# A change to a kernel

A Trainium2 kernel in Tile. Each change is traced through the code before it is run; then its result is given, and at the end why.

## The inputs

From the reference program:

~~~python
D_MODEL = 1024
BATCH = 1
SEQ = 1024
DEPTH = 1
CHUNK = 64
CONV_DIM = D_MODEL // 2
CONV_WIDTH = 31
N_HEADS = 8
HEAD_DIM = 64
ATT_DIM = N_HEADS * HEAD_DIM
QBLOCK = 128
D_FF = ((8 * D_MODEL + 3 * 256 - 1) // (3 * 256)) * 256
EPS = 1e-6
IN_COLS = 2 * CONV_DIM + 3 * ATT_DIM + 2 * D_MODEL
kernel_name = "hybrid_conformer_conv_stickbreaking_block"
_drawn_inputs = setup_inputs
def setup_inputs(seed: int = 0) -> dict:
    key = jax.random.key(seed)
    ks = jax.random.split(key, 20)
    f32 = jnp.float32
    def w(k, shape, fan_in):
        return jax.random.normal(k, shape, f32) * (fan_in ** -0.5)
    def gain(k, n):
        return 1.0 + 0.05 * jax.random.normal(k, (n,), f32)
    def bias(k, n):
        return 0.02 * jax.random.normal(k, (n,), f32)
    return {
        'x': jax.random.normal(ks[0], (BATCH, SEQ, D_MODEL), f32),
        'norm_mix_pre': gain(ks[1], D_MODEL),
        'w_in': w(ks[2], (D_MODEL, IN_COLS), D_MODEL),
        'conv_dw_w': w(ks[3], (CONV_WIDTH, CONV_DIM), CONV_WIDTH),
        'conv_dw_b': bias(ks[4], CONV_DIM),
        'conv_ln_g': gain(ks[5], CONV_DIM),
        'conv_ln_b': bias(ks[6], CONV_DIM),
        'w_conv_branch': w(ks[7], (CONV_DIM, D_MODEL), CONV_DIM),
        'b_conv_branch': bias(ks[8], D_MODEL),
        'w_att_branch': w(ks[9], (ATT_DIM, D_MODEL), ATT_DIM),
        'w_out': w(ks[10], (D_MODEL, D_MODEL), D_MODEL),
        'norm_mix_post': gain(ks[11], D_MODEL),
        'norm_ffn_pre': gain(ks[12], D_MODEL),
        'w_ffn_up': w(ks[13], (D_MODEL, 2 * D_FF), D_MODEL),
        'w_ffn_down': w(ks[14], (D_FF, D_MODEL), D_FF),
        'norm_ffn_post': gain(ks[15], D_MODEL),
    }
def setup_inputs(seed=0):
    import zlib
    import numpy as np
    out = dict(_drawn_inputs(seed))
    spreads = {}
    factors = {'conv_ln_b': 4.867, 'b_conv_branch': 3.19}
    for name, (base, spread) in spreads.items():
        noise = np.random.default_rng([zlib.crc32(name.encode()), seed]).standard_normal(out[name].shape)
        drawn = base * np.exp(spread * noise) if base else spread * noise
        out[name] = __import__('jax').numpy.asarray(drawn.astype(out[name].dtype))
    for name, factor in factors.items():
        out[name] = (out[name] * factor).astype(out[name].dtype)
    return out
~~~

## The kernel

This version passes the check below. Parts that the changes do not touch are left out, as marked.

~~~python
from contextlib import ExitStack
import concourse.bass as bass
import concourse.tile as tile
from concourse import mybir
from concourse._compat import with_exitstack
F32 = mybir.dt.float32
F32R = mybir.dt.float32r
BF16 = mybir.dt.bfloat16
AF = mybir.ActivationFunctionType
ALU = mybir.AluOpType
PSUM = bass.MemoryType.PSUM
DRAM = bass.MemoryType.DRAM
P = 128
S = 1024
D = 1024
NT = S // P
NK = D // P
HALF = 512
CONV_W = 31
NCB = 4
# ... lines 21 to 27 stand in the diff
QSCALE = 0.125
ROOT = 1.0 / 32.0
VG, VF, VLG, VLB, VDB, VBB = 0, 8, 16, 20, 24, 28
NVEC = 36
@with_exitstack
def layer_kernel(ctx, tc, x, vecs, dww, gains, ident_d, mask_d, wv, wi, wbr, wo, wu, wd, out):
    nc = tc.nc
    PE, V, A, G, SP = nc.tensor, nc.vector, nc.scalar, nc.gpsimd, nc.sync
    def pool(name, bufs=1, **kw):
        return tc.tile_pool(name=name, bufs=bufs, reuse_waits="tile", **kw)
    const = ctx.enter_context(pool("const"))
    smp = ctx.enter_context(pool("smp"))
    wst = ctx.enter_context(pool("wst"))
    big_ctx = ExitStack()
    big = big_ctx.enter_context(pool("big"))
    work_ctx = ExitStack()
    work = work_ctx.enter_context(pool("work"))
    drp = ctx.enter_context(tc.tile_pool(name="drp", bufs=1, space=DRAM))
    x1d = drp.tile([S, D], F32, name="x1d")
# ... lines 47 to 51 left out
    hH = big.tile([P, NK, S], F32R, name="hH")
    hL = big.tile([P, NK, S], F32R, name="hL")
    def load_w(src, pl=None, bufs=2, n=1024, sub=None):
        pl = pl or wst
        raw = wst.tile([P, 1024], F32, name="wraw", tag="wraw", bufs=2)[:, 0:n]
        SP.dma_start(out=raw, in_=src)
        wh = pl.tile([P, n], F32R, name="wh", tag="wh", bufs=bufs)
        wl = pl.tile([P, n], F32R, name="wl", tag="wl", bufs=bufs)
        A.activation(out=wh, in_=raw, func=AF.Copy)
        (sub or G).tensor_tensor(out=wl, in0=raw, in1=wh.bitcast(F32), op=ALU.subtract)
        return wh, wl
    def mm3(ps, steps, first=True, last=True):
        n = len(steps)
        for j, (lh, ll, rh, rl) in enumerate(steps):
            PE.matmul(ps, lhsT=lh, rhs=rh, start=(first and j == 0), stop=False)
            PE.matmul(ps, lhsT=lh, rhs=rl, start=False, stop=False)
        for j, (lh, ll, rh, rl) in enumerate(steps):
            PE.matmul(ps, lhsT=ll, rhs=rh, start=False, stop=(last and j == n - 1))
    def dense_T(w, c, ps, rhs=None, nk=NK):
        wh, wl = w
        cs = slice(c * HALF, (c + 1) * HALF)
        steps = []
# ... lines 74 to 78 left out
    def w4(nm):
        return work.tile([P, S + 32], F32, name=nm, tag="w4", bufs=3)
    def small(nm, n=1):
# ... lines 82 to 89 left out
        G.tensor_tensor(out=r, in0=v, in1=mhalf if n == 1 else mhalf.broadcast_to([P, n]), op=ALU.pow)
        return r
    def transpose_split(psp, tag, src, tb):
        for half in range(2):
            tp = psp.tile([P, 4, P], F32, name="tp", tag=tag)
# ... lines 95 to 108 left out
    def v_block(ws, tb):
        ps = psd.tile([P, HALF], F32, name="psv", tag="d")
        steps = []
        for k in range(NK):
            wh, wl = ws[k // 4]
# ... lines 114 to 121 left out
        src = ps[:, 0:256].rearrange("p (h d) -> p h d", d=64)
        A.activation(out=v[:, :, 0:64], in_=src, func=AF.Copy)
        V.tensor_tensor(out=v[:, :, 64:128], in0=src, in1=v[:, :, 0:64].bitcast(F32), op=ALU.subtract)
        return v
    vts = []
    with pool("prep") as pp:
# ... lines 128 to 133 left out
        def fetch(tb):
            xts[tb] = w4("xt")[:, 0:D]
            for cs in parts_of(tb):
                SP.dma_start(out=xts[tb][:, cs], in_=x[tb * P:(tb + 1) * P, cs])
            if tb == 0:
                SP.dma_start(out=ident, in_=ident_d)
                SP.dma_start(out=gpre, in_=gains[0:1, :].broadcast_to([P, D]))
        def pre(tb):
            if tb > 1:
                fetch(tb)
            xt = xts[tb]
            parts = parts_of(tb)
            junk = pp.tile([P, D], BF16, name="junk", tag="junk", bufs=1)
            sst = small("sst", 2)
# ... lines 148 to 156 left out
        wvt.append(load_w(wv[0, 0], pp, sub=V))
        pre(1)
        wvt.append(load_w(wv[0, 1], pp, sub=V))
        for tb in range(1, NT):
            if tb + 1 < NT:
                pre(tb + 1)
            transpose_split(psz, "z", xts[tb], tb)
            vts.append(v_block(wvt, tb - 1))
        vts.append(v_block(wvt, NT - 1))
    SP.dma_start(out=mask, in_=mask_d)
    SP.dma_start(out=vec, in_=vecs)
    SP.dma_start(out=dw, in_=dww)
    ap_ = att_ctx.enter_context(pool("attp"))
    att_raw = [arp.tile([P, S], F32, name=f"ar{p}", tag="ar", bufs=4) for p in range(4)]
    qfix = []
    for n in range(2):
        q = ap_.tile([P, HALF + 4], F32, name=f"qf{n}", tag=f"qf{n}")
        G.memset(q[:, HALF:HALF + 1], 1.0)
        qfix.append(q)
    qturn = [0]
    def k_tiles():
        return [ap_.tile([P, S], F32R, name="kst", tag="kq", bufs=6) for _ in range(2)]
    def k_chunk(w, ks, c):
        cs = slice(c * HALF, (c + 1) * HALF)
        ps = psd.tile([P, HALF], F32, name="psk", tag="d")
        dense_T(w, c, ps)
        for par in range(2):
            t = ks[par]
            r = slice(par * 64, par * 64 + 64)
            o = slice(64 - par * 64, 128 - par * 64)
            A.activation(out=t[r, cs], in_=ps[r, :], func=AF.Copy)
            V.tensor_tensor(out=t[o, cs], in0=ps[r, :], in1=t[r, cs].bitcast(F32), op=ALU.subtract)
    def q_tiles():
        return [ap_.tile([P, S], F32R, name="qh", tag="kq", bufs=6) for _ in range(2)], ap_.tile([P, S], F32R, name="ql", tag="ql", bufs=2)
    def q_chunk(w, qs, c):
        cs = slice(c * HALF, (c + 1) * HALF)
        ps = psd.tile([P, HALF], F32, name="psq", tag="d")
        dense_T(w, c, ps)
        qh, ql = qs
        for par in range(2):
            th = qh[par]
            r = slice(par * 64, par * 64 + 64)
# ... lines 199 to 205 stand in the diff
        r = slice(par * 64, par * 64 + 64)
        ts_ = slice(i * P, (i + 1) * P)
        nn = max(n, 256)
# ... lines 209 to 215 stand in the diff
        q = qfix[qturn[0] % len(qfix)]
        qturn[0] += 1
        R = ap_.tile([P, HALF + 8], F32, name="R", tag="R", bufs=RBUFS)
        A.activation(out=q[:, 0:n], in_=z[:, 0:n], func=AF.Sigmoid, scale=-1.0)
        A.activation(out=sg[:, 0:n], in_=z[:, 0:n], func=AF.Sigmoid)
        if diag:
            d = q[:, 0:n][:, ::-1]
            V.tensor_tensor_scan(out=R[:, 3:3 + n][:, ::-1], data0=d, data1=d, initial=1.0, op0=ALU.mult, op1=ALU.bypass)
            G.memset(R[:, 3 + n:4 + n], 0.0)
            V.tensor_tensor(out=R[:, 4:3 + n], in0=sg[:, 0:n - 1], in1=R[:, 4:3 + n], op=ALU.mult)
        else:
            d = q[:, 1:n + 1][:, ::-1]
            V.tensor_tensor_scan(out=R[:, 4:4 + n][:, ::-1], data0=d, data1=d, initial=carry, op0=ALU.mult, op1=ALU.bypass)
            G.tensor_tensor(out=R[:, 4:4 + n], in0=sg[:, 0:n], in1=R[:, 4:4 + n], op=ALU.mult)
        return R
    def rows_of(h, m, qk):
        rows = []
        for ii in range(2):
            i = 2 * m + ii
            n_all = (i + 1) * P
            if n_all > HALF:
                r1 = chunk(h % 2, qk, i, 1, n_all - HALF, True, None)
                r0 = chunk(h % 2, qk, i, 0, HALF, False, r1[:, 3:4])
                rows.append((r0, r1))
            else:
                rows.append((chunk(h % 2, qk, i, 0, n_all, True, None), None))
# ... lines 242 to 246 left out
    def av_step(h, m, b, aH, aL, vt):
# ... lines 248 to 251 left out
        for jj in range(2):
            j = 2 * b + jj
            PE.matmul(av, lhsT=vt[j][:, hh, :], rhs=aH[:, jj, :], start=(j == 0), stop=False)
            PE.matmul(av, lhsT=vt[j][:, hh, :], rhs=aL[:, jj, :], start=False, stop=(j == 2 * m + 1))
        if m % 2 == 1 and b == m:
            cs = slice((m // 2) * HALF, (m // 2 + 1) * HALF)
            o = slice((h % 2) * 64, (h % 2) * 64 + 64)
            tmp = ap_.tile([64, HALF], F32, name="avt", tag="avt", bufs=1)
            A.activation(out=tmp, in_=avs[0][64:128, :], func=AF.Copy)
            dst = att_raw[h // 2][o, cs].rearrange("p (u i q) -> p u i q", i=2, q=P)
            for ii in range(2):
                V.tensor_tensor(out=dst[:, :, ii, :], in0=halves(avs[0][0:64, :])[:, :, 1 - ii, :], in1=halves(tmp)[:, :, 1 - ii, :], op=ALU.add)
# ... lines 264 to 266 left out
    def weigh(h, m, rows, vt, mid=None):
        for b in range(m + 1):
            tp = pst.tile([P, 2, 2, P], F32, name="tpa", tag="tp")
            n = 3 if b == m else 4
            for jj in range(2):
                j = 2 * b + jj
                for ii in range(2):
                    if jj == 0 or ii == 1 or b < m:
                        src = rows[ii][j // 4]
                        o = 4 + (j % 4) * P
                        PE.transpose(out=tp[:, jj, 1 - ii, :], in_=src[:, o:o + P], identity=ident)
            aH = ap_.tile([P, 2, 256], F32R, name="aH", tag="aH", bufs=ABUFS)
            aL = ap_.tile([P, 2, 256], F32R, name="aL", tag="aL", bufs=ABUFS)
            flat = [t.rearrange("p a b -> p (a b)") for t in (aH, aL)]
            tpf = tp.rearrange("p a b c -> p (a b c)")[:, 0:n * P]
            A.activation(out=flat[0][:, 0:n * P], in_=tpf, func=AF.Copy)
            V.tensor_tensor(out=flat[1][:, 0:n * P], in0=tpf, in1=flat[0][:, 0:n * P].bitcast(F32), op=ALU.subtract)
            if n == 3:
                for t in flat:
                    G.memset(t[:, n * P:4 * P].bitcast(F32), 0.0)
            pend.append((h, m, b, aH, aL, vt))
            drain(1)
            if mid and b == 1:
                mid()
    fills = {}
    def at(idx, fn, *args):
        fills.setdefault(idx, []).append((fn, args))
    wts, pairs = {}, {}
    def load_pair(pr, what):
        wts[what] = load_w(wi[(12 if what == "k" else 8) + pr])
        if what == "k":
# ... lines 298 to 304 stand in the diff
        wts[f"v{kk}"] = load_w(wv[1, kk])
    def v2_block(tb):
        vts2.append(v_block([wts["v0"], wts["v1"]], tb))
    us = []
    def load_glu(cb, what):
        wts[what] = load_w(wi[{"g": 4, "a": 0, "t": 28}[what] + cb])
        if what == "g":
            u = w4("u")
            G.memset(u[:, 0:CONV_W - 1], 0.0)
            us.append(u)
    def glu_chunk(cb, what, c, bank):
        ps = bank("psg")
        dense_T(wts[what], c, ps)
        dst = us[cb][:, CONV_W - 1 + c * HALF:CONV_W - 1 + (c + 1) * HALF]
        if what == "g":
            A.activation(out=dst, in_=ps, func=AF.Sigmoid)
        else:
            V.tensor_tensor(out=dst, in0=ps, in1=dst, op=ALU.mult)
    def bank_d(nm):
        return psd.tile([P, HALF], F32, name=nm, tag="d")
# ... lines 325 to 331 left out
    for pr, (l0, l1, c0, c1, c2, c3) in ((1, (2, 3, 4, 6, 8, 9)), (2, (10, 11, 12, 13, 14, 15)), (3, (19, 20, 21, 23, 24, 25))):
        at(l0, load_pair, pr, "k")
        at(l1, load_pair, pr, "q")
        at(c0, pair_chunk, pr, "k", 0)
        at(c1, pair_chunk, pr, "q", 0)
        at(c2, pair_chunk, pr, "k", 1)
        at(c3, pair_chunk, pr, "q", 1)
# ... lines 339 to 341 left out
    for tb in range(NT):
# ... lines 343 to 357 left out
    for idx in range(4 * NH + 1):
# ... lines 359 to 364 left out
        if prev:
            mid = (lambda: glu_chunk(1, "a", 1, bank_d)) if cur is None else None
# ... lines 367 to 371 left out
    def bank(nm):
        return ps8.tile([P, HALF], F32, name=nm, tag="d")
    with pool("mix") as mp:
# ... lines 375 to 384 left out
        def dw_ops(cb):
# ... lines 386 to 388 left out
            def first():
# ... lines 390 to 397 left out
            ops = [(first, ())]
# ... lines 399 to 412 left out
        def att_split(pr):
            th = mp.tile([P, S], F32R, name="attH", tag="hl", bufs=8)
# ... lines 415 to 435 left out
        order = [("t", 0), ("t", 1), ("g", 2), ("a", 2), ("t", 2), ("g", 3), ("a", 3), ("t", 3), ("t", 4), ("t", 5), ("t", 6), ("t", 7)] + [("c", d) for d in range(NK)]
# ... lines 437 to 450 left out
        for pr in range(4):
# ... lines 452 to 455 left out
        for kind, j in order:
# ... lines 457 to 461 left out
            if kind == "t":
                w2 = next_branch()
                mg = mp.tile([P, S], F32, name="mg", tag="mg", bufs=8)
                for c in range(2):
                    cs = slice(c * HALF, (c + 1) * HALF)
# ... lines 467 to 496 left out
        for c in range(2):
            cs = slice(c * HALF, (c + 1) * HALF)
# ... lines 499 to 502 left out
        for cb in range(NCB):
            for c in range(2):
                cs = slice(c * HALF, (c + 1) * HALF)
# ... lines 506 to 511 left out
        V.tensor_tensor(out=sqs[3], in0=sqs[2], in1=sqs[3], op=ALU.add)
        V.tensor_tensor(out=sqs[3], in0=sqs[1], in1=sqs[3], op=ALU.add)
# ... lines 514 to 516 left out
        for tb in range(NT):
# ... lines 518 to 522 left out
        for cb in range(NCB):
            for c in range(2):
                cs = slice(c * HALF, (c + 1) * HALF)
# ... lines 526 to 530 left out
            V.tensor_tensor(out=sy, in0=accs[cb], in1=sy, op=ALU.mult)
            th = mp.tile([P, S], F32R, name="yH", tag="hl", bufs=8)
            tl = mp.tile([P, S], F32R, name="yL", tag="hl", bufs=8)
            A.activation(out=th, in_=sy, func=AF.Copy)
            V.tensor_tensor(out=tl, in0=sy, in1=th.bitcast(F32), op=ALU.subtract)
            yHL.append((th, tl))
        def conv_out(d):
            w2 = next_branch()
            for c in range(2):
                cs = slice(c * HALF, (c + 1) * HALF)
                pb = bank("pb")
                dense_T(w2, c, pb, yHL, 4)
                sgt = gates[d][c]
                V.scalar_tensor_tensor(out=sgt, in0=pb, scalar=vec[:, VBB + d:VBB + d + 1], in1=sgt, op0=ALU.add, op1=ALU.mult)
                V.tensor_tensor(out=merged[d][:, cs], in0=merged[d][:, cs], in1=sgt, op=ALU.add)
        def merge_split(d):
            for c in range(2):
                cs = slice(c * HALF, (c + 1) * HALF)
                A.activation(out=hH[:, d, cs], in_=merged[d][:, cs], func=AF.Copy)
                V.tensor_tensor(out=hL[:, d, cs], in0=merged[d][:, cs], in1=hH[:, d, cs].bitcast(F32), op=ALU.subtract)
# ... lines 551 to 554 left out
            gate_half(d, 1)
        for d in range(NK):
            conv_out(d)
            if d + ahead < NK:
                gate_half(d + ahead, 0)
                gate_half(d + ahead, 1)
                if d + ahead == NK - 1:
                    for k in range(2):
                        wos.append(load_w(wo[k]))
                    for dd in range(d + 1):
                        merge_split(dd)
            else:
                merge_split(d)
    mix_ctx.close()
    tctx = ExitStack()
# ... lines 570 to 578 stand in the diff
        tsl, es = slice(tb * P, (tb + 1) * P), slice(e * HALF, (e + 1) * HALF)
        for d in ds:
            PE.matmul(pb, lhsT=hH[:, d, tsl], rhs=wos[d][0][:, es], start=(d == 0), stop=False)
            PE.matmul(pb, lhsT=hL[:, d, tsl], rhs=wos[d][0][:, es], start=False, stop=False)
            PE.matmul(pb, lhsT=hH[:, d, tsl], rhs=wos[d][1][:, es], start=False, stop=(d == NK - 1))
# ... lines 584 to 589 stand in the diff
        pos_[tb] = [bank("po"), bank("po")]
    for d in range(NK):
        for tb in range(2):
            for e in range(2):
                out_steps(tb, e, [d], pos_[tb][e])
    normed = {}
    def post(tb):
        tsl = slice(tb * P, (tb + 1) * P)
        xt = op_.tile([P, D], F32, name="xr", tag="xr", bufs=3)
        SP.dma_start(out=xt, in_=x[tsl, :])
        sst = small("sst", 2)
        x1 = w4("x1")[:, 0:D]
        for e in range(2):
            es = slice(e * HALF, (e + 1) * HALF)
            A.activation(out=x1[:, es], in_=pos_[tb][e], func=AF.Square, scale=ROOT, accum_out=sst[:, e:e + 1])
        r = power_of(sst[:, 0:1], 1, sst[:, 1:2])
        for e in range(2):
            es = slice(e * HALF, (e + 1) * HALF)
            V.scalar_tensor_tensor(out=x1[:, es], in0=pos_[tb][e], scalar=r, in1=gpost[:, es], op0=ALU.mult, op1=ALU.mult)
        V.tensor_tensor(out=x1, in0=x1, in1=xt, op=ALU.add)
        SP.dma_start(out=x1d[tsl, :], in_=x1)
        ssq = small("ssq")
        A.activation(out=xt, in_=x1, func=AF.Square, scale=ROOT, accum_out=ssq)
        r2 = power_of(ssq)
        V.scalar_tensor_tensor(out=xt, in0=x1, scalar=r2, in1=gffn, op0=ALU.mult, op1=ALU.mult)
        normed[tb] = xt
    FIRST, LATER = slice(0, HALF), slice(HALF, S)
    B11 = (hH[:, 0:4, FIRST], hL[:, 0:4, FIRST])
    B21 = (hH[:, 4:8, FIRST], hL[:, 4:8, FIRST])
# ... lines 619 to 624 stand in the diff
            k = half * 4 + kk
            ins = PE.transpose(out=tp[:, kk, :], in_=normed[tb][:, k * P:(k + 1) * P], identity=ident)
            if pin[0]:
                tc.keep_in_program_order(ins)
        return tp
    pin = [False]
    def operands(tb):
        ps = slice((tb % 4) * P, (tb % 4) * P + P)
        def at_(t):
            return [o[:, :, ps] for o in t]
        def as_f32(t):
            return t.bitcast(F32)
        if tb < 4:
            for half, t in ((0, B11), (1, B21)):
                tp = flip(tb, half)
                h, l = at_(t)
# ... lines 641 to 678 stand in the diff
        wl = pl.tile([P, n], F32R, name="wl", tag=f"{tag}l", bufs=bufs)
        A.activation(out=wh, in_=src, func=AF.Copy)
        (low or G).tensor_tensor(out=wl, in0=src, in1=wh.bitcast(F32), op=ALU.subtract)
        return wh, wl
    def prep_a(f):
        raws[f] = [wst.tile([P, 1024], F32, name="rg", tag="wraw", bufs=2)]
        SP.dma_start(out=raws[f][0], in_=wu[f])
        w = split(raws[f][0], wst)
# ... lines 687 to 709 stand in the diff
        raws[f].append(fp.tile([P, 1024], F32, name="ru", tag="ru", bufs=2))
        SP.dma_start(out=raws[f][1], in_=wu[f + NFB])
    def prep_b(f):
        rg, ru = raws[f]
        s12 = fp.tile([P, 1024], F32, name="s12", tag="s", bufs=2)
        s1, s2 = s12[:, 0:HALF], s12[:, HALF:1024]
        V.tensor_tensor(out=s1, in0=ru[:, 0:HALF], in1=ru[:, HALF:1024], op=ALU.add)
        V.tensor_tensor(out=s2, in0=s1, in1=rg[:, 0:HALF], op=ALU.subtract)
        w = split(s12, fp)
        ops[f][5], ops[f][6] = (w, 0), (w, HALF)
        s34 = fp.tile([P, 1024], F32, name="s34", tag="s", bufs=2)
        V.tensor_tensor(out=s34[:, 0:HALF], in0=rg[:, 0:HALF], in1=ru[:, 0:HALF], op=ALU.subtract)
        V.tensor_tensor(out=s34[:, HALF:1024], in0=rg[:, HALF:1024], in1=s2, op=ALU.subtract)
        w = split(s34, fp)
        ops[f][7], ops[f][3] = (w, 0), (w, HALF)
    def prep_c(f):
        ops[f][4] = (split(raws[f][1][:, HALF:1024], fp, HALF, tag="c", bufs=1), 0)
    OPERAND = {1: B11, 2: B21, 3: B22, 4: T4, 5: T1, 6: T2, 7: T3}
# ... lines 728 to 742 stand in the diff
            early[f] = [bank("m1")]
            product(f, 1, early[f][0])
        if len(early[f]) == 1:
            early[f].append(bank("m2"))
            product(f, 2, early[f][1])
# ... lines 748 to 754 stand in the diff
        product(f, 6, p6)
        V.tensor_tensor(out=u2, in0=p6, in1=u2, op=ALU.add)
        mid(0)
        p5 = bank("m5")
        product(f, 5, p5)
        mid(1)
        p7 = bank("m7")
# ... lines 762 to 787 stand in the diff
        else:
            (a11, a21), (a12, a22) = quads[0], quads[1]
            keep(2, a12)
            keep(4, a22)
            s = {i: half_tile(f"sa{i}", "a", 8) for i in (5, 6, 7, 3)}
            G.tensor_tensor(out=s[5], in0=a21, in1=a22, op=ALU.add)
            G.tensor_tensor(out=s[7], in0=a11, in1=a21, op=ALU.subtract)
            G.tensor_tensor(out=s[6], in0=s[5], in1=a11, op=ALU.subtract)
            G.tensor_tensor(out=s[3], in0=a12, in1=s[6], op=ALU.subtract)
# ... lines 797 to 884 stand in the diff
                V.tensor_tensor(out=u2[p], in0=ps, in1=u2[p], op=ALU.add)
            elif i == 7:
                V.tensor_tensor(out=u3[p], in0=ps, in1=u2[p], op=ALU.add)
                G.tensor_tensor(out=u2[p], in0=u2[p], in1=c22[p], op=ALU.add)
                G.tensor_tensor(out=c22[p], in0=u3[p], in1=c22[p], op=ALU.add)
# ... lines 890 to 937 stand in the diff
            if n + AHEAD + 2 < N:
# ... lines 939 to 954 stand in the diff
    from concourse.bass_utils import run_bass_kernel_spmd
    g = {k: np.asarray(v) for k, v in inputs.items()}
    def blocks(w, n):
        kk = w.shape[0] // P
        return np.ascontiguousarray(w.reshape(kk, P, n, P).transpose(2, 1, 0, 3)).reshape(n, P, kk * P)
    def cols(v):
        return v.reshape(-1, P).T
    w_in = g["w_in"]
    vecs = np.concatenate([cols(g[n]) for n in ("norm_mix_pre", "norm_ffn_pre", "conv_ln_g", "conv_ln_b", "conv_dw_b", "b_conv_branch")], axis=1)
    dww = g["conv_dw_w"].T.reshape(NCB, P, CONV_W).transpose(1, 0, 2)
    gains = np.stack([g[n] for n in ("norm_mix_pre", "norm_mix_post", "norm_ffn_pre", "norm_ffn_post")])
    wv = w_in[:, 2048:2560].reshape(2, 4, P, 2, 256).transpose(3, 0, 2, 1, 4).reshape(2, 2, P, 1024)
    idx = np.arange(P)
    mask = np.where(idx[None, :] >= idx[:, None], MASKED, 0.0)
    arrays = {
        "x": g["x"].reshape(S, D),
# ... lines 971 to 978 left out
        "wo": g["w_out"].reshape(NK, P, D),
        "wu": blocks(g["w_ffn_up"], 2 * NFB),
        "wd": g["w_ffn_down"].reshape(NFB // 2, 2, P, 2, HALF).transpose(1, 3, 2, 0, 4).reshape(4, P, NFB // 2 * HALF),
# ... lines 982 to 984 left out
    for name, a in arrays.items():
        a = np.ascontiguousarray(a)
        in_map[f"in_{name}"] = a
        args.append(nc.dram_tensor(f"in_{name}", a.shape, mybir.dt.from_np(a.dtype), kind="ExternalInput").ap())
    args.append(nc.dram_tensor("out_0", (S, D), F32, kind="ExternalOutput").ap())
# ... lines 990 to 992 left out
    return r.results[0]["out_0"].reshape(1, S, D)
~~~

## The check

Each version is built for the chip and then run in the instruction-level simulator with its race detector on. The run must end, and the outputs must be finite and agree with the reference within bounds. A version can fail by a data race, a semaphore race, a deadlock, NaN or inf, wrong values, a read of memory that it has not written, or a refusal by the build. The simulator fills memory that was never written with NaN and refuses most reads of bytes that still belong to an earlier tile. Tile gives a tile its slot at its first write; tiles of one tag take their slots in the order in which the code first writes them, while other ready work may be reordered; a deadlock over slots is found when the kernel is built. The race detector takes semaphore waits and drains, with what follows from them, as order. Queue order serves between TensorE's matmuls and transposes, except in the row-tile case below; on another engine it does not order a compute instruction's write after an earlier compute instruction's read, whatever the distance. It also counts as data races, when nothing orders them, two engines on one PSUM bank and 32-partition quadrant, reads included; two matmuls from different row tiles of one tiling mode into one bank and quadrant; and two Pool instructions in which different Q7 cores both read or both write the same 16 partitions, the cores being counted from each operand's start partition. A wait on an engine's compute instruction covers its earlier compute instructions. Most reads of SBUF or PSUM bytes last written under another tensor's name are refused, padding included.

## Change 1, to the kernel above

~~~diff
--- before.py
+++ after.py
@@ -21,7 +21,7 @@
 NH = 8
 NFB = 22
 RBUFS = 6
-ABUFS = 4
+ABUFS = 3
 SGT = 8
 EPS = 1e-6
 MASKED = -1e30
@@ -199,7 +199,7 @@
             o = slice(64 - par * 64, 128 - par * 64)
             A.activation(out=th[r, cs], in_=ps[r, :], func=AF.Copy, scale=QSCALE)
             SP.dma_start(out=th[o, cs].bitcast(F32), in_=th[r, cs].bitcast(F32))
-            V.scalar_tensor_tensor(out=ql[r, cs], in0=ps[r, :], scalar=QSCALE, in1=th[r, cs].bitcast(F32), op0=ALU.mult, op1=ALU.subtract)
+            V.scalar_tensor_tensor(out=ql[par][r, cs], in0=ps[r, :], scalar=QSCALE, in1=th[r, cs].bitcast(F32), op0=ALU.mult, op1=ALU.subtract)
     def chunk(par, qk, i, c, n, diag, carry):
         ks, (qhs, ql) = qk
         kst, qh = ks[par], qhs[par]
@@ -209,7 +209,7 @@
         z = psz.tile([P, HALF], F32, name="z", tag="z")
         cs = slice(c * HALF, c * HALF + nn)
         PE.matmul(z[:, 0:nn], lhsT=qh[:, ts_], rhs=kst[:, cs], start=True, stop=False)
-        PE.matmul(z[:, 0:nn], lhsT=ql[r, ts_], rhs=kst[r, cs], start=False, stop=True)
+        PE.matmul(z[:, 0:nn], lhsT=ql[par][:, ts_], rhs=kst[:, cs], start=False, stop=True)
         if diag:
             V.tensor_tensor(out=z[:, n - P:n], in0=z[:, n - P:n], in1=mask, op=ALU.add)
         sg = ap_.tile([P, HALF], F32, name="sg", tag="sg", bufs=3)
@@ -298,7 +298,10 @@
             pairs[pr] = ([ap_.tile([P, S], F32R, name="kst", tag=f"k{j}", bufs=1 + j) for j in range(2)], None)
         else:
             qh = [ap_.tile([P, S], F32R, name="qh", tag=f"q{j}", bufs=1 + j) for j in range(2)]
-            pairs[pr] = (pairs[pr][0], (qh, ap_.tile([P, S], F32R, name="ql", tag="ql", bufs=2)))
+            ql = [ap_.tile([P, S], F32R, name="ql", tag=f"ql{j}", bufs=1 + j) for j in range(2)]
+            for j in range(2):
+                G.memset(ql[j][64 - j * 64:128 - j * 64, :].bitcast(F32), 0.0)
+            pairs[pr] = (pairs[pr][0], (qh, ql))
     def pair_chunk(pr, what, c):
         (k_chunk if what == "k" else q_chunk)(wts[what], pairs[pr][what == "q"], c)
     def load_v2(kk):
@@ -570,9 +573,7 @@
     t2 = tctx.enter_context(pool("t2p", side="right")).tile([P, 2, 4, HALF], F32R, name="t2")
     op_ctx = ExitStack()
     op_ = op_ctx.enter_context(pool("outp"))
-    gpost = op_.tile([P, D], F32, name="gpost")
-    gffn = op_.tile([P, D], F32, name="gffn")
-    leadw = [op_.tile([P, HALF], F32R, name=n) for n in ("leadh", "leadl")]
+    t3 = tctx.enter_context(pool("t3p", side="right")).tile([P, 2, 4, HALF], F32R, name="t3")
     def load_o(k):
         wos.append(load_w(wo[k], op_, bufs=6))
     def out_steps(tb, e, ds, pb):
@@ -584,6 +585,8 @@
     pos_ = {}
     for k in range(2, NK):
         load_o(k)
+    gpost = op_.tile([P, D], F32, name="gpost")
+    gffn = op_.tile([P, D], F32, name="gffn")
     SP.dma_start(out=gpost, in_=gains[1:2, :].broadcast_to([P, D]))
     SP.dma_start(out=gffn, in_=gains[2:3, :].broadcast_to([P, D]))
     for tb in range(2):
@@ -619,6 +622,7 @@
     T1 = (hH[:, 0:4, LATER], hL[:, 0:4, LATER])
     B22 = (hH[:, 4:8, LATER], hL[:, 4:8, LATER])
     T2 = (t2[:, 0], t2[:, 1])
+    T3 = (t3[:, 0], t3[:, 1])
     def flip(tb, half):
         tp = bank("tp").rearrange("p (k q) -> p k q", q=P)
         for kk in range(4):
@@ -641,38 +645,38 @@
                 A.activation(out=h, in_=tp, func=AF.Copy)
                 V.tensor_tensor(out=l, in0=tp, in1=as_f32(h), op=ALU.subtract)
             return
-        b11, b22, t1, t2 = map(at_, (B11, B22, T1, T2))
-        sums = [op_.tile([P, 4, P], F32, name=n, tag="sum", bufs=4) for n in ("sum1", "sum2")]
+        b11, b22, t1, t2, t3 = map(at_, (B11, B22, T1, T2, T3))
+        s12 = w4("sums")[:, 0:D].rearrange("p (s k q) -> p s k q", k=4, q=P)
+        s1, s2 = s12[:, 0], s12[:, 1]
+        s3 = op_.tile([P, 4, P], F32, name="sum3", tag="sum3", bufs=1)
         tp = flip(tb, 0)
-        V.tensor_tensor(out=sums[0], in0=tp, in1=as_f32(b11[0]), op=ALU.subtract)
-        G.tensor_tensor(out=sums[0], in0=sums[0], in1=as_f32(b11[1]), op=ALU.subtract)
+        V.tensor_tensor(out=s1, in0=tp, in1=as_f32(b11[0]), op=ALU.subtract)
+        A.activation(out=s3, in_=tp, func=AF.Copy)
+        V.tensor_tensor(out=s1, in0=s1, in1=as_f32(b11[1]), op=ALU.subtract)
         tp = flip(tb, 1)
         A.activation(out=b22[0], in_=tp, func=AF.Copy)
-        V.tensor_tensor(out=sums[1], in0=tp, in1=sums[0], op=ALU.subtract)
+        V.tensor_tensor(out=s2, in0=tp, in1=s1, op=ALU.subtract)
         V.tensor_tensor(out=b22[1], in0=tp, in1=as_f32(b22[0]), op=ALU.subtract)
-        for (h, l), src, eng in ((t2, sums[1], V), (t1, sums[0], G)):
+        V.tensor_tensor(out=s3, in0=tp, in1=s3, op=ALU.subtract)
+        for (h, l), src, eng in ((t2, s2, V), (t1, s1, G), (t3, s3, G)):
             A.activation(out=h, in_=src, func=AF.Copy)
             eng.tensor_tensor(out=l, in0=src, in1=as_f32(h), op=ALU.subtract)
     def prod(ps, w, c0, t, first=True, last=True):
         mm3(ps, [(w[0][:, c0 + k * P:c0 + (k + 1) * P], w[1][:, c0 + k * P:c0 + (k + 1) * P], t[0][:, k, :], t[1][:, k, :]) for k in range(4)], first, last)
     for tb in range(2):
         post(tb)
-    leadraw = None
     for tb in range(2, NT):
         pos_[tb] = [bank("po"), bank("po")]
-        for e in range(2):
-            out_steps(tb, e, range(NK), pos_[tb][e])
+        if tb < NT - 1:
+            for e in range(2):
+                out_steps(tb, e, range(NK), pos_[tb][e])
+        else:
+            for d in range(NK):
+                for e in range(2):
+                    out_steps(tb, e, [d], pos_[tb][e])
         operands(tb - 2)
         post(tb)
-        if tb == 4:
-            leadraw = w4("leadr")[:, 0:HALF]
-            SP.dma_start(out=leadraw, in_=wu[0, :, 0:HALF])
-            A.activation(out=leadw[0], in_=leadraw, func=AF.Copy)
-            G.tensor_tensor(out=leadw[1], in0=leadraw, in1=leadw[0].bitcast(F32), op=ALU.subtract)
     early = {}
-    early[0] = [bank("m1")]
-    prod(early[0][0], leadw, 0, B11)
-    operands(NT - 2)
     raws, ops = {}, {}
     def split(src, pl, n=1024, low=None, tag="w", bufs=2):
         wh = pl.tile([P, n], F32R, name="wh", tag=f"{tag}h", bufs=bufs)
@@ -687,23 +691,47 @@
         ops[f] = {1: (w, 0), 2: (w, HALF)}
     prep_a(0)
     prep_a(1)
-    early[0].append(bank("m2"))
+    early[0] = [bank("m1"), bank("m2")]
+    prod(early[0][0], *ops[0][1], B11)
+    operands(NT - 2)
     prod(early[0][1], *ops[0][2], B21)
-    early[1] = [bank("m1"), bank("m2")]
-    prod(early[1][0], *ops[1][1], B11)
-    prod(early[1][1], *ops[1][2], B21)
+    prep_a(2)
+    for f in (1, 2):
+        early[f] = [bank("m1"), bank("m2")]
+        prod(early[f][0], *ops[f][1], B11)
+        prod(early[f][1], *ops[f][2], B21)
     pin[0] = True
     operands(NT - 1)
     op_ctx.close()
     work_ctx.close()
-    t34 = tctx.enter_context(pool("t34p", side="right")).tile([P, 2, 2, 4, HALF], F32R, name="t34")
-    T3, T4 = [(t34[:, n, 0], t34[:, n, 1]) for n in range(2)]
+    NG = NFB // 2
+    t4 = tctx.enter_context(pool("t4p", side="right")).tile([P, 2, 4, HALF], F32R, name="t4")
+    T4 = (t4[:, 0], t4[:, 1])
     up_ctx = ExitStack()
     fp = up_ctx.enter_context(pool("upp"))
-    NG = NFB // 2
+    for tag, w, n in (("ru", 1024, 2), ("s", 1024, 2)):
+        fp.tile([P, w], F32, name=f"{tag}0", tag=tag, bufs=n)
+    sums = [drp.tile([P, S], F32, name=f"wsum{i}_{j}") for i in (4, 5, 6, 7) for j in range((NG + 1) // 2)]
+    late = []
+    def flush():
+        for to, src in late:
+            SP.dma_start(out=to, in_=src)
+        late.clear()
+    def weight_sums(f):
+        g, o = f // 2, (f % 2) * 256
+        q = fp.tile([P, 4, 256], F32, name="q", tag="q", bufs=1)
+        for r in range(4):
+            SP.dma_start(out=q[:, r, :], in_=wd[r, :, g * HALF + o:g * HALF + o + 256])
+        V.tensor_tensor(out=q[:, 0, :], in0=q[:, 1, :], in1=q[:, 0, :], op=ALU.subtract)
+        V.tensor_tensor(out=q[:, 1, :], in0=q[:, 3, :], in1=q[:, 1, :], op=ALU.subtract)
+        V.tensor_tensor(out=q[:, 3, :], in0=q[:, 3, :], in1=q[:, 0, :], op=ALU.subtract)
+        V.tensor_tensor(out=q[:, 2, :], in0=q[:, 3, :], in1=q[:, 2, :], op=ALU.subtract)
+        to = slice((g % 2) * HALF + o, (g % 2) * HALF + o + 256)
+        for i, r in ((5, 0), (7, 1), (6, 3), (4, 2)):
+            late.append((sums[(i - 4) * ((NG + 1) // 2) + g // 2][:, to], q[:, r, :]))
     acts = [[drp.tile([P, S], F32, name=f"act{i}_{j}") for j in range((NG + 1) // 2)] for i in range(7)]
     def ev(nm):
-        return fp.tile([P, HALF], F32, name=nm, tag="ev", bufs=4)
+        return fp.tile([P, HALF], F32, name=nm, tag="ev", bufs=3)
     def half_tile(nm, tag, bufs):
         return fp.tile([P, HALF], F32, name=nm, tag=tag, bufs=bufs)
     def fetch_up(f):
@@ -728,15 +756,15 @@
     def product(f, i, ps, first=True, last=True):
         w, c0 = ops[f][i]
         prod(ps, w, c0, OPERAND[i], first, last)
-    def difference(to, t):
+    def make_t4():
         for k in range(4):
             tmp = fp.tile([P, 1024], F32, name="tmp", tag="s", bufs=2)
             da, db = tmp[:, 0:HALF], tmp[:, HALF:1024]
-            V.tensor_tensor(out=da, in0=T2[0][:, k, :].bitcast(F32), in1=t[0][:, k, :].bitcast(F32), op=ALU.subtract)
-            G.tensor_tensor(out=db, in0=T2[1][:, k, :].bitcast(F32), in1=t[1][:, k, :].bitcast(F32), op=ALU.subtract)
+            V.tensor_tensor(out=da, in0=T2[0][:, k, :].bitcast(F32), in1=B21[0][:, k, :].bitcast(F32), op=ALU.subtract)
+            G.tensor_tensor(out=db, in0=T2[1][:, k, :].bitcast(F32), in1=B21[1][:, k, :].bitcast(F32), op=ALU.subtract)
             V.tensor_tensor(out=da, in0=da, in1=db, op=ALU.add)
-            A.activation(out=to[0][:, k, :], in_=da, func=AF.Copy)
-            G.tensor_tensor(out=to[1][:, k, :], in0=da, in1=to[0][:, k, :].bitcast(F32), op=ALU.subtract)
+            A.activation(out=T4[0][:, k, :], in_=da, func=AF.Copy)
+            V.tensor_tensor(out=T4[1][:, k, :], in0=da, in1=T4[0][:, k, :].bitcast(F32), op=ALU.subtract)
     quads = {}
     def up(f, mid):
         if f not in early:
@@ -748,7 +776,7 @@
         p1, p2 = early[f]
         u2 = ev("u2")
         A.activation(out=u2, in_=p1, func=AF.Copy)
-        gate1 = half_tile("c11", "c", 4)
+        gate1 = half_tile("c11", "c", 3)
         V.tensor_tensor(out=gate1, in0=p2, in1=u2, op=ALU.add)
         A.activation(out=gate1, in_=gate1, func=AF.Silu)
         p6 = bank("m6")
@@ -762,26 +790,26 @@
         product(f, 7, p7)
         u3 = ev("u3")
         V.tensor_tensor(out=u3, in0=p7, in1=u2, op=ALU.add)
-        up2 = half_tile("c22", "c", 4)
+        up2 = half_tile("c22", "c", 3)
         V.tensor_tensor(out=up2, in0=p5, in1=u3, op=ALU.add)
         V.tensor_tensor(out=u2, in0=p5, in1=u2, op=ALU.add)
+        p3 = bank("m3")
+        product(f, 3, p3)
+        gate2 = half_tile("c12", "c", 3)
+        V.tensor_tensor(out=gate2, in0=p3, in1=u2, op=ALU.add)
+        A.activation(out=gate2, in_=gate2, func=AF.Silu)
+        a2 = half_tile("a2", "a", 8)
+        V.tensor_tensor(out=a2, in0=up2, in1=gate2, op=ALU.mult)
+        mid(2)
         p4 = bank("m4")
         product(f, 4, p4)
         a1 = half_tile("a1", "a", 8)
         V.tensor_tensor(out=a1, in0=u3, in1=p4, op=ALU.subtract)
         V.tensor_tensor(out=a1, in0=a1, in1=gate1, op=ALU.mult)
-        p3 = bank("m3")
-        product(f, 3, p3)
-        mid(2)
-        gate2 = half_tile("c12", "c", 4)
-        V.tensor_tensor(out=gate2, in0=p3, in1=u2, op=ALU.add)
-        A.activation(out=gate2, in_=gate2, func=AF.Silu)
-        a2 = half_tile("a2", "a", 8)
-        V.tensor_tensor(out=a2, in0=up2, in1=gate2, op=ALU.mult)
         g = f // 2
         gs = slice((g % 2) * HALF, (g % 2) * HALF + HALF)
         def keep(i, t):
-            SP.dma_start(out=acts[i - 1][g // 2][:, gs], in_=t)
+            late.append((acts[i - 1][g // 2][:, gs], t))
         quads[f % 2] = (a1, a2)
         if f % 2 == 0:
             keep(1, a1)
@@ -797,88 +825,109 @@
             for i in (5, 7, 6, 3):
                 keep(i, s[i])
     fetch_up(0)
+    prep_b(0)
+    prep_c(0)
+    make_t4()
     fetch_up(1)
-    prep_b(0)
-    difference(T3, B11)
-    prep_c(0)
-    difference(T4, B21)
     for f in range(NFB):
         def mid(n, f=f):
-            if f + 1 >= NFB:
-                return
             if n == 0:
-                if f + 1 > 1:
+                flush()
+                if 2 < f + 1 < NFB:
                     prep_a(f + 1)
+                if 1 < f + 1 < NFB:
                     fetch_up(f + 1)
             elif n == 1:
-                pass
-            else:
+                weight_sums(f)
+            elif f + 1 < NFB:
                 prep_b(f + 1)
                 prep_c(f + 1)
         up(f, mid)
+    flush()
     up_ctx.close()
     tctx.close()
     big_ctx.close()
-    resl = ctx.enter_context(pool("resl"))
-    resr = ctx.enter_context(pool("resr", side="right"))
-    left = [resl.tile([P, HALF], F32, name=f"resl{n}") for n in range(32)]
-    right = [resr.tile([P, HALF], F32, name=f"resr{n}") for n in range(24)]
-    units = left[0::2] + right[16:24] + right[0:8] + left[1:8:2] + left[17:24:2] + right[8:16]
-    Q = {q: units[n * NG:(n + 1) * NG] for n, q in enumerate(("11", "21", "12", "22"))}
-    QROW = {"11": 0, "12": 1, "21": 2, "22": 3}
+    tctx, big_ctx = ExitStack(), ExitStack()
+    NSETS = 6
+    sr = tctx.enter_context(pool("setr", side="right"))
     with pool("downp") as dp:
+        sets = [wst, sr] + [dp] * (NSETS - 2)
+        def of_set(n, nm, dt, tag):
+            pl = sets[n % NSETS]
+            if pl is dp:
+                tag = f"{tag}{n % NSETS}"
+            return pl.tile([P, 1024], dt, name=nm, tag=tag, bufs=2)
+        steps = [list(range(g, min(g + 2, NG))) for g in range(0, NG, 2)]
+        BASE = {1: 0, 2: 2, 3: 3}
+        order = [1, 2, 5, 6, 7, 4, 3]
+        work_list = [(i, gs) for i in order for gs in steps]
+        made = {}
+        def fetch(n):
+            i, gs = work_list[n]
+            w = len(gs) * HALF
+            ra, rb = [of_set(n, nm, F32, "wraw")[:, 0:w] for nm in ("ra", "rb")]
+            if i in BASE:
+                SP.dma_start(out=rb, in_=wd[BASE[i], :, gs[0] * HALF:gs[0] * HALF + w])
+            else:
+                SP.dma_start(out=rb, in_=sums[(i - 4) * len(steps) + gs[0] // 2][:, 0:w])
+            SP.dma_start(out=ra, in_=acts[i - 1][gs[0] // 2][:, 0:w])
+            made[n] = (ra, rb)
+        def ready(n):
+            both = []
+            for src, eng in zip(made[n], (G, V)):
+                w = src.shape[1]
+                h, l = of_set(n, "wh", F32R, "wh")[:, 0:w], of_set(n, "wl", F32R, "wl")[:, 0:w]
+                A.activation(out=h, in_=src, func=AF.Copy)
+                eng.tensor_tensor(out=l, in0=src, in1=h.bitcast(F32), op=ALU.subtract)
+                both.append((h, l))
+            made[n] = both
+        def cell(n, p, ps):
+            i, gs = work_list[n]
+            (ah, al), (bh, bl) = made[n]
+            todo = []
+            for j, g in enumerate(gs):
+                o = j * HALF
+                cs, ns = slice(o + p * P, o + (p + 1) * P), slice(o, o + HALF)
+                todo.append((ah[:, cs], al[:, cs], bh[:, ns], bl[:, ns]))
+            mm3(ps, todo, first=gs[0] == 0, last=gs[-1] == NG - 1)
+        N = len(work_list)
+        AHEAD = 3
+        with tc.high_priority(400):
+            for n in range(2):
+                fetch(n)
+        for n in range(2, AHEAD + 2):
+            fetch(n)
+        for n in range(AHEAD):
+            ready(n)
         gpo = dp.tile([P, D], F32, name="gpo")
         SP.dma_start(out=gpo, in_=gains[3:4, :].broadcast_to([P, D]))
         def four(nm):
             return [dp.tile([P, HALF], F32, name=f"{nm}{p}") for p in range(4)]
-        u2, c11 = four("du2"), four("dc11")
-        u3, c22 = left[9:16:2], left[25:32:2]
+        u2, u3, c11, c22 = four("du2"), four("du3"), four("dc11"), four("dc22")
         c12, c21 = u2, u3
-        steps = [list(range(g, min(g + 2, NG))) for g in range(0, NG, 2)]
-        pend_q = {}
-        def load_q(q, gs):
-            for g in gs:
-                SP.dma_start(out=Q[q][g], in_=wd[QROW[q], :, g * HALF:(g + 1) * HALF])
-        SOURCE = {1: "11", 2: "21", 5: "11", 6: "11", 7: "12", 4: "11", 3: "22"}
-        NEEDS = {1: "11", 2: "21", 5: "12", 6: "22"}
-        def weights(i, gs, pl):
-            for g in gs:
-                t = Q[SOURCE[i]][g]
-                if i == 5:
-                    V.tensor_tensor(out=t, in0=Q["12"][g], in1=t, op=ALU.subtract)
-                elif i == 6:
-                    V.tensor_tensor(out=t, in0=Q["22"][g], in1=t, op=ALU.subtract)
-                elif i == 7:
-                    V.tensor_tensor(out=t, in0=Q["22"][g], in1=t, op=ALU.subtract)
-                elif i == 4:
-                    V.tensor_tensor(out=t, in0=t, in1=Q["21"][g], op=ALU.subtract)
-            wh = pl.tile([P, 1024], F32R, name="wh", tag="wh", bufs=2)
-            wl = pl.tile([P, 1024], F32R, name="wl", tag="wl", bufs=2)
-            for n, g in enumerate(gs):
-                ns = slice(n * HALF, (n + 1) * HALF)
-                A.activation(out=wh[:, ns], in_=Q[SOURCE[i]][g], func=AF.Copy)
-                V.tensor_tensor(out=wl[:, ns], in0=Q[SOURCE[i]][g], in1=wh[:, ns].bitcast(F32), op=ALU.subtract)
-            return wh, wl
-        def squares(row, half, src, sst):
+        sst1 = [dp.tile([P, 2], F32, name=f"ss1{p}") for p in range(4)]
+        def square(half, src, sst):
             junk = dp.tile([P, HALF], BF16, name="junk", tag="junk", bufs=1)
             A.activation(out=junk, in_=src, func=AF.Square, scale=ROOT, accum_out=sst[:, half:half + 1])
-        def finish(tb, parts, sst, eng):
-            tsl = slice(tb * P, (tb + 1) * P)
+        def gained(e, t, eng):
+            eng.tensor_tensor(out=t, in0=t, in1=gpo[:, e * HALF:(e + 1) * HALF], op=ALU.mult)
+        def x1_of(tb):
             xt = dp.tile([P, D], F32, name="x1r", tag="x1r", bufs=2)
-            SP.dma_start(out=xt, in_=x1d[tsl, :])
+            SP.dma_start(out=xt, in_=x1d[tb * P:(tb + 1) * P, :])
+            return xt
+        def finish(tb, parts, sst, xt):
             r = power_of(sst[:, 0:1], 1, sst[:, 1:2])
             for e in range(2):
                 es = slice(e * HALF, (e + 1) * HALF)
-                V.scalar_tensor_tensor(out=parts[e], in0=parts[e], scalar=r, in1=gpo[:, es], op0=ALU.mult, op1=ALU.mult)
-                eng.tensor_tensor(out=parts[e], in0=parts[e], in1=xt[:, es], op=ALU.add)
-                SP.dma_start(out=out[tsl, es], in_=parts[e])
-        sst1 = [dp.tile([P, 2], F32, name=f"ss1{p}") for p in range(4)]
+                V.scalar_tensor_tensor(out=parts[e], in0=parts[e], scalar=r, in1=xt[:, es], op0=ALU.mult, op1=ALU.add)
+                SP.dma_start(out=out[tb * P:(tb + 1) * P, es], in_=parts[e])
         def evacuate(i, p, ps):
             if i == 1:
                 A.activation(out=u2[p], in_=ps, func=AF.Copy)
             elif i == 2:
                 V.tensor_tensor(out=c11[p], in0=ps, in1=u2[p], op=ALU.add)
-                squares(p, 0, c11[p], sst1[p])
+                square(0, c11[p], sst1[p])
+                gained(0, c11[p], G)
             elif i == 5:
                 A.activation(out=c22[p], in_=ps, func=AF.Copy)
             elif i == 6:
@@ -890,48 +939,18 @@
             elif i == 4:
                 V.tensor_tensor(out=c21[p], in0=u3[p], in1=ps, op=ALU.subtract)
                 sst = small("ss2", 2)
-                squares(p + 4, 0, c21[p], sst)
-                squares(p + 4, 1, c22[p], sst)
-                finish(p + 4, (c21[p], c22[p]), sst, G)
+                square(0, c21[p], sst)
+                square(1, c22[p], sst)
+                gained(0, c21[p], V)
+                gained(1, c22[p], G)
+                finish(p + 4, (c21[p], c22[p]), sst, x1_of(p + 4))
             else:
+                xt = x1_of(p)
                 V.tensor_tensor(out=c12[p], in0=ps, in1=u2[p], op=ALU.add)
-                squares(p, 1, c12[p], sst1[p])
-                finish(p, (c11[p], c12[p]), sst1[p], G if p < 2 else V)
-        order = [1, 2, 5, 6, 7, 4, 3]
-        work_list = [(i, gs) for i in order for gs in steps]
-        made = {}
-        def fetch(n):
-            i, gs = work_list[n]
-            if i in NEEDS:
-                load_q(NEEDS[i], gs)
-            a = (wst, dp)[n % 2].tile([P, 1024], F32, name="ra", tag="wraw", bufs=2)[:, 0:len(gs) * HALF]
-            SP.dma_start(out=a, in_=acts[i - 1][gs[0] // 2][:, 0:len(gs) * HALF])
-            made[n] = a
-        def ready(n):
-            i, gs = work_list[n]
-            pl = (wst, dp)[n % 2]
-            wh = pl.tile([P, 1024], F32R, name="wh", tag="wh", bufs=2)[:, 0:len(gs) * HALF]
-            wl = pl.tile([P, 1024], F32R, name="wl", tag="wl", bufs=2)[:, 0:len(gs) * HALF]
-            A.activation(out=wh, in_=made[n], func=AF.Copy)
-            G.tensor_tensor(out=wl, in0=made[n], in1=wh.bitcast(F32), op=ALU.subtract)
-            made[n] = ((wh, wl), weights(i, gs, pl))
-        def cell(n, p, ps):
-            i, gs = work_list[n]
-            (ah, al), (bh, bl) = made[n]
-            todo = []
-            for j, g in enumerate(gs):
-                o = j * HALF
-                cs, ns = slice(o + p * P, o + (p + 1) * P), slice(o, o + HALF)
-                todo.append((ah[:, cs], al[:, cs], bh[:, ns], bl[:, ns]))
-            mm3(ps, todo, first=gs[0] == 0, last=gs[-1] == NG - 1)
-        N = len(work_list)
-        AHEAD = 1
-        for n in range(AHEAD + 2):
-            fetch(n)
-        for n in range(AHEAD):
-            ready(n)
-        LATE = 2
-        banks = {}
+                square(1, c12[p], sst1[p])
+                gained(1, c12[p], V)
+                finish(p, (c11[p], c12[p]), sst1[p], xt)
+        banks = []
         for n, (i, gs) in enumerate(work_list):
             if gs[0] == 0:
                 banks = [bank("md") for _ in range(4)]
@@ -939,16 +958,18 @@
                 fetch(n + AHEAD + 2)
             if n + AHEAD < N:
                 ready(n + AHEAD)
-            if n >= N - LATE:
+            if i == order[-1]:
                 continue
             for p in range(4):
                 cell(n, p, banks[p])
                 if gs[-1] == NG - 1:
                     evacuate(i, p, banks[p])
         for p in range(4):
-            for n in range(N - LATE, N):
+            for n in range(N - len(steps), N):
                 cell(n, p, banks[p])
-            evacuate(3, p, banks[p])
+            evacuate(order[-1], p, banks[p])
+    tctx.close()
+    big_ctx.close()
 def kernel(**inputs):
     import numpy as np
     import concourse.bacc as bacc
~~~

### Trace

1. Hunks in order.
 - ABUFS goes 4→3 (tags aH and aL, 2 KiB per slot).
 - `q_chunk`, `chunk` and `load_pair`: `ql` becomes two tiles, tags ql0 (1 buf) and ql1 (2 bufs), the other half zeroed by Pool, and the second score matmul uses K=128.
 - Output phase: `leadw` goes, a 16 KiB `t3` opens on the right, `gpost` and `gffn` are allocated later.
 - `operands` gains T3, `s12` in tag w4, and `sum3`.
 - The out loop for tb=7 runs d-major.
 - The early block gains `prep_a(2)` and early[2].
 - `t34` becomes `t4`; `upp` is laid out with ru and s first; `weight_sums` writes DRAM `sums`; `late`/`flush` is added; ev and c drop to 3.
 - `make_t4` replaces `difference`; p3 and p4 swap; `mid` is rewritten.
 - Down phase: resident quadrants go, six tile sets, AHEAD=3, `gained`/`x1_of`, and the last product is issued whole at the end.

2. ql zeros. For j=0 the memset covers rows 64:128 and `q_chunk` writes `ql[0][0:64]`; for j=1 it covers 0:64 and the write is 64:128. All 128 rows are therefore written before `lhsT=ql[par][:, ts_]`. The zero half meets the low part of k, which `k_chunk` writes in `t[o, cs]`, so the product is unchanged. The new matmul has the full K=128 like its partner. The `bitcast(F32)` memset is a 4-byte SBUF write by Pool, which is legal.
 Does ql0 with one buffer stall? At idx 3 the memset for pair 1 waits for head 0's last read of the old ql0. That read takes no new ql0 slot and waits neither for the memset nor for anything that waits for it, so it proceeds whichever side of the fills it stands. The fill order itself is left out; `q_tiles`, of which no caller is printed, still builds a single `ql`.
 Space: ql 8→12 KiB, aH/aL 16→12 KiB, net zero.

3. ABUFS=3. `drain(1)` follows each append; its body is left out. If it leaves one entry, one pending tile plus one being built is two, within three.

4. Space.
 - Output phase after, in KiB: wst 24, big 64, work 12.375 (3 × 4224 bytes), t2 16, t3 16, outp 48+8+12+2=70. Sum 202.375.
 - Upp phase before: 24+64+16+32+68=204. After: 24+64+48 and ru 8, s 8, q 4, ev 6, c 6, a 16, w 16, ch/cl 4 = 68, again 204.
 - const and smp are the same in both, so neither the output phase nor the upp phase exceeds the 204 that already fitted.
 - Down phase: six sets × 24 = 144, plus gpo 4, four lists 32, x1r 8, junk 1: about 189.

5. Operand algebra. s1 = tp0−B11, s2 = tp1−s1, s3 = tp1−tp0. Formerly T3 = T2−B11 = tp1−(tp0−B11)−B11 = tp1−tp0, so they agree. `make_t4` gives T2−B21 as before. V and ACT both read `tp`; Tile orders a same-bank pair within one tensor. Closed.

6. The early block, by slots. Lines: `prep_a(0)`, `prep_a(1)`, then m1 and m2 of f=0 around `operands(NT - 2)`, then `prep_a(2)`, then products for f in (1, 2), then `pin[0] = True`, `operands(NT - 1)`.
 Banks first: if the hidden pool holds eight, as the name `ps8` suggests, six are held by early[0..2] and two are left for the two `tp` tiles. That suffices.
 Now tag wraw in wst, bufs=2: `raws[f] = [wst.tile([P, 1024], F32, name="rg", tag="wraw", bufs=2)]`. rg0 takes one slot, rg1 the other, and rg2 needs rg0's or rg1's slot back. Who reads rg0 last? Not `split`, since `prep_b` has `rg, ru = raws[f]` and `in1=rg[:, 0:HALF]`, and the s34 lines read rg again. `prep_b(0)` stands after `fetch_up(0)`, after `work_ctx.close()`. rg1 lasts longer, to `prep_b(1)` in `mid(2)` of up(0). So the DMA into rg2 must wait for `prep_b(0)`, which the code writes later.
 In the earlier kernel `prep_a(2)` came in up(1), after `prep_b(0)`, so the question did not arise.

7. Can `prep_b(0)` run ahead? It needs `ru` and both `s` tiles (s12 and s34) in `upp`, opened after outp and work close. The left stack above big held work (0 to 12.375 KiB) and outp above it. The placeholder loop puts ru at about 0–8 KiB and s at about 8–16 KiB, over all three w4 slots and the start of outp. Even elsewhere, 68 KiB of upp would lie over the 82 KiB of work plus outp.
 One w4 slot holds `s12 = w4("sums")` of `operands(7)`. It is written from `tp = flip(7, 0)` and is live until T1 and T2 of tb=7 are split from it. So `prep_b(0)` waits for `operands(7)`.

8. Can `operands(7)` run before early[2]? Its `tp` comes from `bank("tp")`, tag "d" in `ps8`, the tag of `early[2] = [bank("m1"), bank("m2")]`. Tiles of one tag are first written in code order, so tp(7) follows the first write of both early[2] banks. `tc.keep_in_program_order(ins)` with `pin[0] = True` appears to fix the same order again. The first write of early[2][0] is a matmul with `*ops[2][1]`, split from rg2.
 The circle: rg2's DMA waits for `prep_b(0)` to free rg0; `prep_b(0)` waits for upp bytes held by sums(7); sums(7) waits for tp(7); tp(7) waits for early[2]; early[2] waits for rg2. No link depends on timing.

9. Is there an escape? rg0 could leave early only if `prep_b` did not read it, and it does, in three instructions. The wh/wl slots of f=0 free after its two products, so they are not the obstacle; wraw alone is.

10. The remaining places. `weight_sums`: 5=12−11, 7=22−12, 6=22−(12−11), 4=that−21, matching the former chain; offsets cover 22 × 256 columns. `q` with one buffer: its four stores are issued by `flush()` in mid(0) before the next `q` in mid(1). Tag a: eight tiles per pair of f, and the stores of f=1 are issued in f=2's mid(0), before reuse at f=3. Tags ev and c with 3 close likewise. Down sets: fetch(n+5) takes the set of n−1, whose cells are already issued; the last six entries 36..41 occupy six distinct sets. `square` precedes `gained`, so the norm sees unscaled values.

11. Weighing. One fault was found, and it lies in slot allocation, so it should surface while the kernel is built, before any simulated instruction. No wrong value or race was found to compete with it. The residual doubt is where the allocator puts upp's tiles. The forecast is a deadlock over the wraw slots, closed through the upp region and the PSUM tag.

Verdict before the run: it deadlocks (chance of passing: 14 in 100).

### Result

The version deadlocked.

~~~text
DeadlockException: Deadlock detected!
Tile rg_6572 (needed by I-6573, InstDMACopy from kernel.py::689) is waiting for a slot of tag 'wraw' of pool 'wst' (bufs=2); all of that tag's slots are held by rg_6509, rg_6515.
If the tiles on a line above must be live at the same time, raise bufs= for their tag or give some of them another tag.
  line 1011, in kernel: with tile.TileContext(nc) as tc:
~~~

## Trying a fix

Steps 6 to 9 found this. Tile `rg_6572` is rg of block 2, fetched by the DMA I-6573 at line 689; the holders `rg_6509` and `rg_6515` are blocks 0 and 1. A repair can split block 2 without a third `wraw` slot. A `w4` slot serves, refetched later.

~~~diff
--- before.py
+++ after.py
@@ -685,8 +685,15 @@
         (low or G).tensor_tensor(out=wl, in0=src, in1=wh.bitcast(F32), op=ALU.subtract)
         return wh, wl
-    def prep_a(f):
+    def fetch_gate(f):
         raws[f] = [wst.tile([P, 1024], F32, name="rg", tag="wraw", bufs=2)]
         SP.dma_start(out=raws[f][0], in_=wu[f])
-        w = split(raws[f][0], wst)
+    def prep_a(f, lead=False):
+        if lead:
+            src = w4("rgl")[:, 0:D]
+            SP.dma_start(out=src, in_=wu[f])
+        else:
+            fetch_gate(f)
+            src = raws[f][0]
+        w = split(src, wst)
         ops[f] = {1: (w, 0), 2: (w, HALF)}
     prep_a(0)
@@ -696,5 +703,5 @@
     operands(NT - 2)
     prod(early[0][1], *ops[0][2], B21)
-    prep_a(2)
+    prep_a(2, lead=True)
     for f in (1, 2):
         early[f] = [bank("m1"), bank("m2")]
@@ -834,4 +841,6 @@
             if n == 0:
                 flush()
+                if f + 1 == 2:
+                    fetch_gate(2)
                 if 2 < f + 1 < NFB:
                     prep_a(f + 1)
~~~

The lead copy frees its `w4` slot after `split`, so early[2] no longer waits for `prep_b(0)`. The kept copy takes a `wraw` slot in `mid(0)` of up(1), after `prep_b(0)` released rg0, and `fetch_up(2)` still finds `raws[2]`. No space is added. The `wh` and `wl` slots of block 0 end with its two products. What remains is any fault behind the deadlock: the bank count, the unprinted lines and the new down phase. Chance of passing: 76 in 100.

The patched version passed the check.

The pass confirms that freeing early[2] from a third `wraw` slot ends the deadlock; where `upp` lies it does not show. The patch cures the fault for the check, was not run on a chip, and keeps all three early pairs of products. It costs a second read of `wu[2]` and a turn of a `w4` slot. A third `wraw` buffer was not tested: it would add 4 KiB to the 204 KiB of step 4, which leave out `const` and `smp`. The Trainium skill's page on SBUF gives about 208 KiB usable per partition, so it may not fit.

## Why change 1 failed

The deciding rule comes from the code and the message together: a tag's slot frees only after its tile's last use, and here that use, a read in `prep_b(0)`, waits, through pool bytes and a PSUM tag, on the tile asking for the slot. The message prints only the slot wait; the other links are read from the code. Before the change the third gate block was fetched in `up(1)`, after `prep_b(0)` was written, which protected these lines.

On a chip. The build stops while the instructions are being ordered, so no program exists and nothing reaches a chip.

The trace in hindsight. Steps 6 to 8 decided it and hold. Recounted: outp 70 KiB, 202.375 in all; upp 68 both before and after; 42 work items with the last six 36..41.

The overlay in step 7 rests on assumed pool placement, which no message shows. Its fallback, that `upp` would lie over work and outp wherever its tags stood, does not close the circle alone: the bytes that `prep_b(0)` needs must belong to a tile that waits for `operands(NT - 1)`, such as its `sums`, `sum3` or `normed[7]`. The eight banks in step 6 rest on the name `ps8`. The patched version still holds six banks for early[0..2] while `operands(NT - 1)` runs, and it passed, so the banks suffice for the check, whatever their number. Step 3 rests on the left-out `drain`, step 2 on unseen fill order. The patched version keeps ABUFS 3, the split `ql`, the pool sizes, `weight_sums`, the tag counts and the six down sets, so those doubts are settled for the check too. The runs showed no second fault.

To carry over. When a prefetch is moved earlier, count the live tiles of its tag up to each tile's last use. If the count exceeds `bufs`, follow what that last use waits for, including pool bytes and the order of PSUM tiles of one tag.
